# A change to a kernel

A Trainium2 kernel in raw Bass. Each change is traced through the code before it is run; then its result is given, and at the end why.

## The inputs

From the reference program:

~~~python
D_MODEL = 1024
BATCH = 1
SEQ = 512
DEPTH = 2
N_EVEN = (DEPTH + 1) // 2
N_ODD = DEPTH // 2
ALPHA = (2.0 * DEPTH) ** 0.25
BETA = (8.0 * DEPTH) ** -0.25
LN_EPS = 1e-5
NEG_INF = -1e30
D_S5 = D_MODEL // 2
S5_GROUP = 16
S5_GROUPS = D_S5 // S5_GROUP
S5_STATE = 64
DT_MIN = 0.001
DT_MAX = 0.1
D_CONV = D_MODEL // 2
CONV_WIDTH = 31
EVEN_IN = D_S5 + 2 * D_CONV
HEAD_DIM = 64
N_HEADS = D_MODEL // HEAD_DIM
N_KV_HEADS = 4
GQA = N_HEADS // N_KV_HEADS
CMP_LEN = 32
CMP_STRIDE = 16
SEL_LEN = 64
N_SELECT = 16
WINDOW = 512
Q_BLOCK = 64
FORCE_BONUS = 1e4
ROPE_THETA = 10000.0
Q_WIDTH = N_HEADS * HEAD_DIM
KV_WIDTH = N_KV_HEADS * HEAD_DIM
GATE_WIDTH = 3 * N_HEADS
ODD_IN = Q_WIDTH + 6 * KV_WIDTH + GATE_WIDTH
N_EXPERTS = 64
TOP_K = 8
D_EXPERT = D_MODEL // 4
D_SHARED = D_MODEL // 4
ROUTE_SCALE = 2.5
EXPERT_BLOCK = 128
kernel_name = "s5_conformer_nsa_moe_hybrid"
~~~

The reference program's inputs, by name, type and shape:

~~~text
x: float32 [1, 512, 1024]
ev_w_in: float32 [1, 1024, 1536]
ev_b_in: float32 [1, 1536]
s5_lam_re: float32 [1, 32, 64]
s5_lam_im: float32 [1, 32, 64]
s5_log_dt: float32 [1, 32]
s5_b_re: float32 [1, 32, 64, 16]
s5_b_im: float32 [1, 32, 64, 16]
s5_c_re: float32 [1, 32, 16, 64]
s5_c_im: float32 [1, 32, 16, 64]
s5_d: float32 [1, 32, 16]
s5_w_glu: float32 [1, 512, 512]
s5_b_glu: float32 [1, 512]
cv_w: float32 [1, 31, 512]
cv_b: float32 [1, 512]
cv_ln_g: float32 [1, 512]
cv_ln_b: float32 [1, 512]
ev_w_out: float32 [1, 1024, 1024]
od_w_in: float32 [1, 1024, 2608]
cmp_w_k: float32 [1, 32, 64, 64]
cmp_w_v: float32 [1, 32, 64, 64]
cmp_pe_k: float32 [1, 32, 64]
cmp_pe_v: float32 [1, 32, 64]
od_w_out: float32 [1, 1024, 1024]
ln1_g: float32 [2, 1024]
ln1_b: float32 [2, 1024]
ln2_g: float32 [2, 1024]
ln2_b: float32 [2, 1024]
router_w: float32 [2, 1024, 64]
router_b: float32 [2, 64]
ex_w_gate: float32 [2, 64, 1024, 256]
ex_w_up: float32 [2, 64, 1024, 256]
ex_w_down: float32 [2, 64, 256, 1024]
sh_w_gate: float32 [2, 1024, 256]
sh_w_up: float32 [2, 1024, 256]
sh_w_down: float32 [2, 256, 1024]
~~~

## The kernel

This version passes the check below. Parts that the changes do not touch are left out, as marked.

~~~python
from contextlib import ExitStack
import numpy as np
from concourse import mybir
from concourse.bass import IndirectOffsetOnAxis, ds
BF16 = mybir.dt.bfloat16
F32, F32R, U32, I32 = mybir.dt.float32, mybir.dt.float32r, mybir.dt.uint32, mybir.dt.int32
ALU, ACT, AX = mybir.AluOpType, mybir.ActivationFunctionType, mybir.AxisListType
class Names:
    pass
P = 128
SEQ, D, NT = 512, 1024, 4
KC = D // P
E, TOPK, DE = 64, 8, 256
HC = DE // P
ALPHA, EPS, ROUTE_SCALE = 4.0 ** 0.25, 1e-5, 2.5
HP = P // 2
STEPS, SLOTS = 3, 4
MIN_ROUNDS, MAX_ROUNDS = SEQ * TOPK // P // SLOTS, 31
# ... lines 19 to 21 left out
class Part:
    def __init__(self, nc, name):
        self.nc, self.name, self.stack, self.sems = nc, name, ExitStack(), []
    def __enter__(self):
        return self
    def __exit__(self, *exc):
        done = self.stack.__exit__(*exc)
        if exc[0] is None and self.sems:
            self.nc.clear_and_free_semaphores(self.sems)
            self.nc.all_engine_barrier()
        return done
    def sb(self, name, shape, dtype=F32):
        return self.stack.enter_context(self.nc.sbuf_tensor(f"{self.name}_{name}", shape, dtype))
    def ps(self, name, shape, dtype=F32):
        return self.stack.enter_context(self.nc.psum_tensor(f"{self.name}_{name}", shape, dtype))
    def sem(self, name):
        self.sems.append(self.nc.alloc_semaphore(f"{self.name}_{name}"))
        return self.sems[-1]
class Chain:
    def __init__(self, sem):
        self.sem, self.count = sem, 0
    def mark(self, instruction):
        instruction.then_inc(self.sem, 1)
        self.count += 1
        return self.count
    def link(self, engine, instruction):
        engine.wait_ge(self.sem, self.mark(instruction))
def emit_transposes(pe, x_sb, ident, banks, done, evacuated):
    for c in range(KC):
        if c >= 2:
            pe.wait_ge(evacuated[c % 2], c // 2)
        for i in range(NT):
            mm = pe.transpose(banks[c % 2][:, i * P:(i + 1) * P],
                              x_sb[:, i, :].rearrange("t (k c) -> t c k", c=KC)[:, c, :], ident)
        mm.then_inc(done, 1)
# ... lines 57 to 63 stand in the diff
        owner_id = s.sb("owner_id", [1, NBT], I32)
        last_round = s.sb("last_round", [E, 1], I32)
        per_slot = 2 * KC * DE + HC * D
        weights = s.sb("weights", [P, (SLOTS - 1) * per_slot])
        wide = g.wide[:].rearrange("p k d -> p (k d)")
        spaces = [weights[:, j * per_slot:(j + 1) * per_slot] for j in range(SLOTS - 1)] + [wide[:, 0:per_slot]]
# ... lines 70 to 88 left out
        scores, biased, rest, sel, gate, pos = [early[:, q * NT * E:(q + 1) * NT * E].rearrange("p (i e) -> p i e", i=NT) for q in range(6)]
        posT, selT, gateT = [early[0:E, 6 * NT * E + q * SEQ:6 * NT * E + (q + 1) * SEQ] for q in range(3)]
        flat_xgT = xgT[:].rearrange("p k t -> p (k t)")
        rw = flat_xgT[:, 0:KC * E].rearrange("p (c e) -> p c e", c=KC)
        gleft = flat_xgT[:, KC * E:KC * E + NT * NBT].rearrange("p (i b) -> p i b", i=NT)
        rb = s.sb("rb", [P, E])
        top = s.sb("top", [P, NT, 8])
# ... lines 96 to 98 left out
        nchunk = s.sb("nchunk", [E, 2])
        incl, excl = s.sb("incl", [E, 2]), s.sb("excl", [E, 2])
        need_a, need_all = s.sb("need_a", [E, 1]), s.sb("need_all", [E, 1])
        room, nsmall, small_no, excess = s.sb("room", [E, 1]), s.sb("nsmall", [E, 1]), s.sb("small_no", [E, 1]), s.sb("excess", [E, 1])
        spill_slot, spills, small_base = s.sb("spill_slot", [E, 1]), s.sb("spills", [E, 1]), s.sb("small_base", [E, 1])
        large, small, spilt = s.sb("large", [E, NBT]), s.sb("small", [E, NBT]), s.sb("spilt", [E, NBT])
        owner, ownbase, below = s.sb("owner", [E, NBT]), s.sb("ownbase", [E, NBT]), s.sb("below", [E, NBT])
# ... lines 106 to 113 stand in the diff
        nchunk_ready, incl_done, owner_ready = s.sem("nchunk_ready"), s.sem("incl_done"), s.sem("owner_ready")
        ids_done, below_ready, rank_done = s.sem("ids_done"), s.sem("below_ready"), s.sem("rank_done")
# ... lines 116 to 131 left out
        half_done, folded, summed, stored = s.sem("half_done"), s.sem("folded"), s.sem("summed"), s.sem("stored")
        adds = Chain(s.sem("adds"))
        dve_steps = Chain(s.sem("dve_steps"))
        block = s.stack.enter_context(nc.Block())
        def load_gu(sp, e, j):
            for k, src in enumerate((w["ex_w_gate"], w["ex_w_up"])):
                sp.dma_start(wgu[j][:, k], src[layer, ds(e, 1)].rearrange("o (p c) f -> p (o c) f", c=KC)).then_inc(gu_landed[j], 16)
        def load_dn(sp, e, j):
            sp.dma_start(wdn[j][:, :, :], w["ex_w_down"][layer, ds(e, 1)].rearrange("o (p c) n -> p (o c) n", c=HC)).then_inc(dn_landed[j], 16)
        def rounds(eng):
            eng.wait_ge(owners, 2)
            last = eng.value_load(last_round[0:1, 0:1], min_val=MIN_ROUNDS - 1, max_val=MAX_ROUNDS - 1)
# ... lines 144 to 157 left out
        def later(t, k, n):
# ... lines 159 to 172 stand in the diff
                load_gu(sp, e, j)
# ... lines 174 to 217 left out
            if out is None:
                sp.wait_ge(summed, 1)
                g.load_wide(sp, w["od_w_in_heads"].rearrange("(p c) f -> p c f", c=KC)[:, :, 0:D])
            else:
                for i in range(NT):
                    norm.wait_tile(sp, i)
# ... lines 224 to 226 left out
        def _(pool):
# ... lines 228 to 261 left out
            for t, last in rounds(pool):
                for k in range(STEPS):
                    if not last:
                        gather_next(t, k)
# ... lines 266 to 280 stand in the diff
                for k in range(a, b):
                    mm = pe.matmul(bG[:, :], g.xT[:, k, i * P:(i + 1) * P], sgu[:, :, k, :],
                                   start=(k == 0), stop=(k == KC - 1))
                if b == KC:
                    mm.then_inc(sh_gu_done, 1)
            def shared_transposes(i):
                pe.wait_ge(sh_hid_ready, i + 1)
                if i:
                    pe.wait_ge(sh_hidT_ready, i)
                for k in range(HC):
                    mm = pe.transpose(bH[:, k * P:(k + 1) * P],
                                      hid[:].rearrange("t (k c) -> t c k", c=HC)[:, k, :], c["ident"])
                mm.then_inc(sh_hidT_done, 1)
# ... lines 294 to 354 left out
            def down(t, k):
# ... lines 356 to 366 left out
                for half in range(2):
                    cols = slice(half * 512, (half + 1) * 512)
                    for n in range(HC):
                        if not paired(t, k):
                            mm = pe.matmul(bY[half][:, :], hidT[:, n, :], wdn[j][:, n, cols], start=(n == 0), stop=(n == HC - 1))
                        else:
                            for h in range(2):
# ... lines 374 to 382 stand in the diff
                    pe.matmul(bS[:, i * E:(i + 1) * E], c["ones"], sel[:, j, :], start=False, stop=(j == i - 1))
# ... lines 384 to 404 stand in the diff
                pe.matmul(bX[0][:, i * NBT:(i + 1) * NBT], posT[:, i * P:(i + 1) * P], owner[:], start=True, stop=False)
                pe.matmul(bX[0][:, i * NBT:(i + 1) * NBT], c["negones"][0:E, :], ownbase[:], start=False, stop=True)
                mm = pe.matmul(bX[1][:, i * NBT:(i + 1) * NBT], gateT[:, i * P:(i + 1) * P], owner[:], start=True, stop=True)
            mm.then_inc(tab_done, 1)
            pe.wait_ge(below_ready, 1)
# ... lines 410 to 424 stand in the diff
            shared_transposes(2)
            shared_gate_up(3, 0, 8)
            shared_down(2)
            shared_transposes(3)
# ... lines 429 to 449 left out
            for i in range(NT):
                if i >= 2:
                    pe.wait_ge(folded, i - 1)
                for r in range(ON_PE):
                    pe.wait_ge(landed[i][r // 2], 16)
                    for h in range(2):
                        mm = pe.matmul(bsum[i % 2][h][:, :], c["ident"], pieces[4 * i + r // 2][:, r % 2, h * 512:(h + 1) * 512],
                                       start=(r == 0), stop=(r == ON_PE - 1))
# ... lines 458 to 468 stand in the diff
                    act.wait_ge(sh_hid_ready, i)
                act.activation(sil[:], bG[:, 0:DE], ACT.Silu).then_inc(sh_silu_ready, 1)
            def shared_copy_hidden(i):
                act.wait_ge(sh_hidT_done, i + 1)
                if i:
                    act.wait_ge(sh_dn_done, i)
                act.activation(hidT[:].rearrange("p c t -> p (c t)"), bH[:, 0:DE], ACT.Copy).then_inc(sh_hidT_ready, 1)
            def copy_rows(t, k):
                act.wait_ge(xT_done, step_no(t, k) + 1)
                act.activation(xgT[:, 0:4, :].rearrange("p k t -> p (k t)"), bX[0][:, :], ACT.Copy).then_inc(xT_a, 1)
# ... lines 479 to 484 left out
            def copy_hidden(t, k):
                act.wait_ge(hidT_done, step_no(t, k) + 1)
                act.activation(hidT[:].rearrange("p c t -> p (c t)"), bH[:, 0:DE], ACT.Copy).then_inc(hidT_ready, 1)
            def scale(t, k):
# ... lines 489 to 491 left out
                if begun(uses(t, k)):
# ... lines 493 to 504 stand in the diff
            shared_copy_hidden(2)
            shared_silu(3)
            shared_copy_hidden(3)
# ... lines 508 to 513 left out
            for t, last in rounds(act):
                for k in range(STEPS):
                    copy_hidden(t, k)
                    if not last or k + 1 < STEPS:
                        silu(*later(t, k, 1))
                    if not last or k + 2 < STEPS:
                        copy_rows(*later(t, k, 2))
                    scale(t, k)
            for i in range(NT):
# ... lines 523 to 531 stand in the diff
                    dve.wait_ge(sh_hidT_done, i)
                dve.tensor_tensor(hid[:], sil[:], bG[:, DE:2 * DE], ALU.mult).then_inc(sh_hid_ready, 1)
            def shared_sum(i):
# ... lines 535 to 537 left out
                for h in range(2):
                    cols = slice(h * 512, (h + 1) * 512)
                    last = dve.scalar_tensor_tensor(g.x[:, i, cols], g.x[:, i, cols], ALPHA, bY[h][:, :],
                                                    ALU.mult, ALU.add)
                last.then_inc(acc_ready, 1)
            def one_hot(t, k):
# ... lines 544 to 546 left out
                if not paired(t, k):
                    dve.tensor_tensor(hot[:], c["slotno"].unsqueeze(1).to_broadcast([P, NT, P]),
                                      posb[:, :, ds(slot(t, k), 1)].to_broadcast([P, NT, P]), ALU.is_equal).then_inc(hot_ready, 1)
                else:
                    for h in range(2):
                        last = dve.tensor_tensor(hot2[h][:, :, HP * h:HP * h + HP], c["slotno"][:, 0:HP].unsqueeze(1).to_broadcast([P, NT, HP]),
                                                 posb[:, :, ds(slot(t, k) + h, 1)].to_broadcast([P, NT, HP]), ALU.is_equal)
                    last.then_inc(hot_ready, 1)
            def take_list(t, k):
# ... lines 556 to 560 left out
                dve.tensor_scalar(free1[:], bL[:, 9:10], 1.0, c["negtrash"], ALU.subtract, ALU.mult).then_inc(listed_ready, 1)
                dve.wait_ge(listed_ready, b + 1)
                dve.tensor_tensor(idx[k][:], listed[k][:, 0:2], free1[:].to_broadcast([P, 2]), ALU.add).then_inc(idx_ready, 1)
# ... lines 564 to 570 left out
            def copy_rows(t, k):
                dve.wait_ge(xT_done, step_no(t, k) + 1)
                dve.tensor_copy(xgT[:, 4:8, :].rearrange("p k t -> p (k t)"), bX[1][:, :]).then_inc(xT_v, 1)
# ... lines 574 to 579 left out
            def scale(t, k):
# ... lines 581 to 585 left out
                dve.tensor_scalar(y[k][:, 512:1024], bY[1][:, :], sgate[k][:, 0:1], None, ALU.mult).then_inc(y_v, 1)
# ... lines 587 to 601 stand in the diff
            dve.tensor_reduce(nchunk[:], over[:], AX.X, ALU.add).then_inc(nchunk_ready, 1)
            dve.tensor_tensor(pos.rearrange("p i e -> p (i e)"), bS[:, 0:NT * E],
                              sel.rearrange("p i e -> p (i e)"), ALU.mult).then_inc(pos_ready, 1)
            link(dve.tensor_tensor(gate, scores, sel, ALU.mult))
            link(dve.tensor_reduce(gsum[:], gate, AX.X, ALU.add))
            link(dve.reciprocal(ginv[:], gsum[:]))
            for i in range(NT):
                last = dve.tensor_scalar(gate[:, i, :], gate[:, i, :], ginv[:, i:i + 1], ROUTE_SCALE, ALU.mult, ALU.mult)
            last.then_inc(gate_ready, 1)
            dve.wait_ge(nchunk_ready, 1)
# ... lines 612 to 620 stand in the diff
            mark(dve.tensor_scalar(room[:], last_round[:], 1.0, 2.0, ALU.add, ALU.mult))
            dve.wait_ge(dve_steps.sem, dve_steps.count - 1)
            mark(dve.tensor_scalar(large[:], c["aslot"][0:E, :], excl[:, 0:1], None, ALU.is_ge))
# ... lines 624 to 630 stand in the diff
            link(dve.tensor_tensor(small[:], small[:], spilt[:], ALU.add))
            dve.tensor_tensor(owner[:], large[:], small[:], ALU.add).then_inc(owner_ready, 1)
# ... lines 633 to 639 stand in the diff
            dve.wait_ge(tt_done, 1)
# ... lines 641 to 646 stand in the diff
            dve.wait_ge(gate_hi, 1)
            link(dve.tensor_tensor(gleft, gates, entry[:, :, :, 6], ALU.subtract))
# ... lines 649 to 655 stand in the diff
            one_hot(0, 0)
# ... lines 657 to 693 left out
            for i in range(NT):
                dve.wait_ge(half_done, i + 1)
                for h in range(2):
                    cols = slice(h * 512, (h + 1) * 512)
                    last = adds.mark(dve.tensor_tensor(g.x[:, i, cols], g.x[:, i, cols], bsum[i % 2][h][:, :], ALU.add))
                dve.wait_ge(adds.sem, last)
                dve.sem_inc(folded, 1)
                for r in range(ON_PE, TOPK):
                    if r < TOPK - 1:
                        adds.link(dve, add_row(i, r))
                    else:
                        add_row(i, r).then_inc(summed, 1)
                dve.wait_ge(summed, i + 1)
# ... lines 707 to 743 left out
def make_wide(nc, g):
    g.wide = nc.alloc_sbuf_tensor("wide", [P, KC, D], F32)
    g.wide_landed = nc.alloc_semaphore("wide_landed")
    loads = []
    def load_wide(sp, source):
        loads.append(source)
# ... lines 750 to 776 stand in the diff
    def dve_tile(self, dve, i):
        for h in range(2):
            last = self.steps.mark(dve.bn_stats(self.stats[:, i, h, :], self.g.x[:, i, h * 512:(h + 1) * 512]))
        dve.wait_ge(self.steps.sem, last)
        dve.bn_aggr(self.mv[:, i, :], self.stats[:, i, :, :]).then_inc(self.mv_ready, 1)
        dve.wait_ge(self.mv_ready, i + 1)
        dve.scalar_tensor_tensor(self.g.x[:, i, :], self.g.x[:, i, :], self.mv[:, i, 0:1], self.gamma[:],
# ... lines 784 to 846 stand in the diff
LC = P // GS
NCH = SEQ // LC
NPAIR = (TAPS + 1) // 2
# ... lines 850 to 858 left out
NCOLS = COLS["ident2"][1]
# ... lines 860 to 874 left out
def even_mixer(nc, g, w, yT):
    with Part(nc, "even") as outer:
        e = Names()
        cols = outer.sb("cols", [P, NCOLS])
        e.cols = cols
# ... lines 880 to 893 left out
def even_in_project(nc, g, w, e):
    with Part(nc, "evin") as s:
# ... lines 896 to 904 left out
        bank = [s.ps(f"bank{k}", [P, 512]) for k in range(8)]
        win_landed = [s.sem(f"win_landed{k}") for k in range(3)]
        cols_loaded, bc_loaded, cleared, bdiag_ready = s.sem("cols_loaded"), s.sem("bc_loaded"), s.sem("cleared"), s.sem("bdiag_ready")
        xt_done, xt_a, xt_v = s.sem("xt_done"), s.sem("xt_copied_act"), s.sem("xt_copied_dve")
        done, u_ready, u_stored, u_moved = s.sem("product_done"), s.sem("u_ready"), s.sem("u_stored"), s.sem("u_moved")
# ... lines 910 to 914 left out
        dve_steps = Chain(s.sem("dve_steps"))
        col = e.col
        block = s.stack.enter_context(nc.Block())
# ... lines 918 to 941 left out
        def _(pool):
            pool.memset(e.bdiag[:], 0.0).then_inc(cleared, 1)
            for k in range(2):
                pool.memset(e.h2[k][:, :, 0:TAPS - 1], 0.0).then_inc(cleared, 1)
                pool.memset(e.h2[k][:, :, TAPS - 2 + SEQ], 0.0).then_inc(cleared, 1)
            pool.wait_ge(cleared, 5)
            pool.wait_ge(bc_loaded, 32)
            for q in range(2):
                for k in range(2):
                    pool.tensor_copy(e.bdiag[HP * q:HP * q + HP, :, k, GS * q:GS * q + GS], e.b[HP * q:HP * q + HP, k]).then_inc(bdiag_ready, 1)
# ... lines 952 to 1147 left out
        bY = [s.ps(f"bY{k}", [P, 512]) for k in range(4)]
        dve_steps = Chain(s.sem("dve_steps"))
# ... lines 1150 to 1155 left out
        block = s.stack.enter_context(nc.Block())
# ... lines 1157 to 1176 left out
        def _(pool):
            pool.memset(toep[:], 0.0).then_inc(cleared, 1)
            pool.memset(state[:, :, :, 0], 0.0).then_inc(padded, 1)
# ... lines 1180 to 1224 left out
        def _(act):
            for b in range(4):
                h, q = b // 2, b % 2
                act.wait_ge(y_done, h + 1)
                act.activation(ysb[:, G // 2 * h:G // 2 * (h + 1), :].rearrange("p (j q) k -> p q j k", q=2)[:, q],
                               bY[b][:, :].rearrange("p (j k) -> p j k", k=NCH), ACT.Copy).then_inc(y_copied, 1)
                if b == 1:
                    act.wait_ge(conv_done, 1)
                    act.activation(yT[:, CT, :], conv_bank[0][:, :], ACT.Identity, bias=col["cv_b"][:, 0:1]).then_inc(conv_copied, 1)
            for t in range(1, CT):
                act.wait_ge(conv_done, t + 1)
                act.activation(yT[:, CT + t, :], conv_bank[t][:, :], ACT.Identity, bias=col["cv_b"][:, t:t + 1]).then_inc(conv_copied, 1)
# ... lines 1237 to 1279 left out
        sq, std, rstd, eps = s.sb("sq", [P, CT, SEQ]), s.sb("std", [P, SEQ]), s.sb("rstd", [P, SEQ]), s.sb("eps", [P, 1])
        bank = [s.ps(f"bank{k}", [P, 512]) for k in range(4)]
# ... lines 1282 to 1284 left out
        mean_done, cen_ready, sq_ready, var_done, std_ready, rstd_ready, norm_ready = (
            s.sem("mean_done"), s.sem("cen_ready"), s.sem("sq_ready"), s.sem("var_done"), s.sem("std_ready"), s.sem("rstd_ready"), s.sem("norm_ready"))
        eps_ready = s.sem("eps_ready")
        col, uT = e.col, e.uT
        block = s.stack.enter_context(nc.Block())
        @block.sync
        def _(sp):
            sp.dma_start(wglu[:], w["s5_w_glu"][0].rearrange("(c p) f -> p c f", p=P)).then_inc(wglu_landed, 16)
            g.load_wide(sp, w["ev_w_out"][0].rearrange("(c p) n -> p c n", p=P))
# ... lines 1294 to 1376 left out
        bank = [s.ps(f"bank{k}", [P, 512]) for k in range(8)]
        landed = [s.sem(f"landed{k}") for k in range(2)]
        xt_done, xt_a, xt_v = s.sem("xt_done"), s.sem("xt_copied_act"), s.sem("xt_copied_dve")
        done, raw_ready, rot_done, turned_ready, roped = s.sem("product_done"), s.sem("raw_ready"), s.sem("rot_done"), s.sem("turned_ready"), s.sem("roped")
        v_done, v_ready, vc_ready = s.sem("v_done"), s.sem("v_ready"), s.sem("vc_ready")
        block = s.stack.enter_context(nc.Block())
# ... lines 1383 to 1387 left out
        def _(sp):
            src = w["od_w_in_heads"].rearrange("(p c) f -> p c f", c=KC)
            for k, (lo, hi) in enumerate(((KC_COL, KS_COL), (KS_COL, ODD_IN))):
                sp.dma_start(win[:, :, lo - KC_COL:hi - KC_COL], src[:, :, lo:hi]).then_inc(landed[k], 16)
            for k, name in enumerate(("cmp_w_k", "cmp_w_v")):
                for half in range(2):
                    sp.dma_start(a.cw[k][64 * half:64 * half + 64], w[name][0].rearrange("l d e -> d l e")).then_inc(a.cw_landed[k], 16)
            for k, name in enumerate(("kc", "vc")):
                sp.dma_start(a.kT[name][:, NP2, 0:CLEN], w["pe_columns"][:, k * CLEN:(k + 1) * CLEN]).then_inc(a.pe_landed, 16)
# ... lines 1397 to 1457 left out
        def _(dve):
            for k in range(1, KC, 2):
                dve.wait_ge(xt_done, k + 1)
                dve.tensor_copy(g.xT[:, k, :], bank[1][:, :]).then_inc(xt_v, 1)
            for n in range(NR):
                dve.wait_ge(raw_ready, n + 1)
                if n >= 2:
                    dve.wait_ge(roped, n - 1)
                dve.tensor_tensor(turned[:, n % 2, 0, :], raw[:, n % 2, :], g.c["cos"], ALU.mult)
                dve.wait_ge(rot_done, n + 1)
                dve.tensor_tensor(turned[:, n % 2, 1, :], bank[4 + n % 2][:, :], g.c["sin"], ALU.mult).then_inc(turned_ready, 1)
        @block.gpsimd
        def _(pool):
            for name in ("kc", "vc"):
                pool.memset(a.kT[name][:, NP2, CLEN:], 0.0)
            for n in range(NR):
                pool.wait_ge(turned_ready, n + 1)
                pool.tensor_tensor(roped_tiles[n][1], turned[:, n % 2, 0, :], turned[:, n % 2, 1, :], ALU.add).then_inc(roped, 1)
# ... lines 1476 to 1478 left out
        shift = s.sb("shift", [P, 2])
        vT = s.sb("vT", [P, NP2, 2 * 32])
        bank = [s.ps(f"bank{k}", [P, 512]) for k in range(3)]
        done, shift_ready, ready, vt_done, v_ready = (
            s.sem("products_done"), s.sem("shift_ready"), s.sem("ready"), s.sem("vt_done"), s.sem("v_ready"))
        cleared = s.sem("cleared")
        block = s.stack.enter_context(nc.Block())
        @block.gpsimd
        def _(pool):
            pool.memset(vT[:], 0.0).then_inc(cleared, 1)
            pool.memset(a.kcmp[:, :, NCMP:], 0.0).then_inc(cleared, 1)
# ... lines 1490 to 1507 left out
        def _(dve):
            dve.wait_ge(done, 1)
            for k in range(2):
                dve.tensor_copy(shift[:, k:k + 1], bank[k][:, NP2 * NCMP:NP2 * NCMP + 1]).then_inc(shift_ready, 1)
            dve.wait_ge(shift_ready, 2)
            dve.wait_ge(cleared, 2)
            for k, rows, out in ((0, slice(0, P), a.kcmp[:, :, 0:NCMP]), (1, slice(64, P), vT[0:64, :, 0:NCMP]),
                                 (1, slice(0, 64), vT[64:P, :, 32:32 + NCMP])):
                dve.tensor_scalar(out, bank[k][rows, 0:NP2 * NCMP].rearrange("p (u n) -> p u n", u=NP2),
                                  shift[rows, k:k + 1], None, ALU.add).then_inc(ready, 1)
            dve.wait_ge(vt_done, 1)
            dve.tensor_copy(a.vcmp[:].rearrange("n u d -> n (u d)"), bank[2][0:64, 0:NP2 * P]).then_inc(v_ready, 1)
def attention(nc, g, w, a, yT):
    units = 8 * NT
    with Part(nc, "att") as s:
# ... lines 1523 to 1533 left out
        inv_ready, coef_ready, scaled = s.sem("inv_ready"), s.sem("coef_ready"), s.sem("scaled")
# ... lines 1535 to 1537 left out
        block = s.stack.enter_context(nc.Block())
# ... lines 1539 to 1561 left out
        def _(sp):
            g.load_wide(sp, w["od_w_out_heads"].rearrange("(c p) n -> p c n", p=P))
# ... lines 1564 to 1678 left out
        def _(dve):
            def mask(n, hb):
                i, width = n % NT, (n % NT + 1) * P
                bank, half = (bSel, bWin)[hb // 2], hb % 2
                dve.tensor_tensor_reduce(prob[n % 3][:, hb, 0:width], bank[:, half, 0:width], g.c["causal"][:, (NT - 1 - i) * P:NT * P],
                                         1.0, 3e38, ALU.add, ALU.min, low[n % 2][:, hb:hb + 1]).then_inc(masked, 1)
# ... lines 1685 to 1707 left out
            def scale(n):
# ... lines 1709 to 1716 left out
                for hb in range(4):
                    dve.tensor_scalar(prob[n % 3][:, hb, 0:width], prob[n % 3][:, hb, 0:width], coef[n % 2][:, hb:hb + 1], None,
                                      ALU.mult).then_inc(scaled, 1)
# ... lines 1720 to 1742 left out
def program(nc, w, out, where):
    g = Names()
    g.h_dram = [nc.dram_tensor(f"h{layer}", (SEQ, D), F32, kind="Internal").ap() for layer in range(2)]
    g.y_dram = [nc.dram_tensor(f"y{layer}", (SEQ * TOPK, D), F32, kind="Internal").ap() for layer in range(2)]
    g.u_dram, g.y_s5_dram = (nc.dram_tensor(k, (DS5, LC, NCH), F32, kind="Internal").ap() for k in ("u_s5", "y_s5"))
    load_constants(nc, g, w["const_table"], where)
    g.x = nc.alloc_sbuf_tensor("x_sb", [P, NT, D], F32)
    g.xT = nc.alloc_sbuf_tensor("xT", [P, KC, SEQ], F32)
# ... lines 1751 to 1760 stand in the diff
def kernel(**inputs):
# ... lines 1762 to 1774 left out
~~~

## The check

Each version is built for the chip and then run in the instruction-level simulator with its race detector on. The run must end, and the outputs must be finite and agree with the reference within bounds. A version can fail by a data race, a semaphore race, a deadlock, NaN or inf, wrong values, a read of memory that it has not written, or a refusal by the build. The simulator fills memory that was never written with NaN and refuses most reads of bytes that still belong to an earlier tile. The race detector takes semaphore waits and drains, with what follows from them, as order. Queue order serves between TensorE's matmuls and transposes, except in the row-tile case below; on another engine it does not order a compute instruction's write after an earlier compute instruction's read, whatever the distance. It also counts as data races, when nothing orders them, two engines on one PSUM bank and 32-partition quadrant, reads included; two matmuls from different row tiles of one tiling mode into one bank and quadrant; and two Pool instructions in which different Q7 cores both read or both write the same 16 partitions, the cores being counted from each operand's start partition. A wait on an engine's compute instruction covers its earlier compute instructions. Most reads of SBUF or PSUM bytes last written under another tensor's name are refused, padding included.

## Change 1, to the kernel above

~~~diff
--- before.py
+++ after.py
@@ -57,7 +57,10 @@
 def moe_layer(nc, g, w, layer, out=None):
     with Part(nc, f"moe{layer}") as s:
         h_dram, y_dram = g.h_dram[layer], g.y_dram[layer]
-        norm = Norm(s, g, w["ln2_g"][layer], w["ln2_b"][layer], alone=True)
+        out_weights = g.wide_value()
+        scale_row, shift_row = s.sb("ln_g", [P, D]), s.sb("ln_b", [P, D])
+        norm1 = Norm(s, g, "ln1", w["ln1_g"][layer], w["ln1_b"][layer], scale_row, shift_row)
+        norm = Norm(s, g, "ln2", w["ln2_g"][layer], w["ln2_b"][layer], scale_row, shift_row)
         c = g.c
         posb = s.sb("posb", [P, NT, NBT + SLOTS])
         entry = s.sb("entry", [P, NT, NBT, NLIST], BF16)
@@ -106,8 +109,10 @@
         bank = [s.ps(f"bank{k}", [P, 512]) for k in range(8)]
         bX, bL, bG, bH, bY, bS = bank[0:2], bank[2], bank[3], bank[4], bank[5:7], bank[7]
         bsum = [bX, [bL, bS]]
+        bout = bank[3:7]
         ON_PE = 5
         loaded, shared_loaded, h_written = s.sem("router_loaded"), s.sem("shared_loaded"), s.sem("h_written")
+        out_done, added = s.sem("out_done"), s.sem("out_added")
         xt_done, xt_a, xt_v = s.sem("xt_done"), s.sem("xt_copied_act"), s.sem("xt_copied_dve")
         logits_done, scores_ready = s.sem("logits_done"), s.sem("scores_ready")
         sel_ready, gate_ready, pos_done, pos_ready = s.sem("sel_ready"), s.sem("gate_ready"), s.sem("pos_done"), s.sem("pos_ready")
@@ -159,14 +164,17 @@
             return t + (k + n) // STEPS, (k + n) % STEPS
         @block.sync
         def _(sp):
+            norm1.load(sp)
             sp.dma_start(rw, w["router_w"][layer].rearrange("(p c) e -> p c e", c=KC)).then_inc(loaded, 16)
             sp.dma_start(rb[:], w["router_b"][layer].partition_broadcast(P)).then_inc(loaded, 16)
             sp.dma_start(sgu[:, 0], w["sh_w_gate"][layer].rearrange("(p c) f -> p c f", c=KC)).then_inc(shared_loaded, 16)
             sp.dma_start(sgu[:, 1], w["sh_w_up"][layer].rearrange("(p c) f -> p c f", c=KC)).then_inc(shared_loaded, 16)
             sp.dma_start(sdn, w["sh_w_down"][layer].rearrange("(p c) n -> p c n", c=HC)).then_inc(shared_loaded, 16)
             for i in range(NT):
+                norm1.wait_tile(sp, i)
                 sp.dma_start(h_dram[i * P:(i + 1) * P, :], g.x[:, i, :]).then_inc(h_written, 16)
             norm.load(sp)
+            sp.wait_ge(out_done, 2 * NT)
             sp.wait_ge(owners, 2)
             for n, j in ((0, 3), (1, 0), (2, 1)):
                 e = sp.value_load(owner_id[0:1, n:n + 1], min_val=0, max_val=E - 1)
@@ -266,15 +274,31 @@
                     send(t, k)
         @block.tensor
         def _(pe):
-            emit_transposes(pe, g.x, c["ident"], bX, xt_done, (xt_a, xt_v))
-            pe.wait_ge(loaded, 32)
-            pe.wait_ge(xt_a, 4)
-            pe.wait_ge(xt_v, 4)
-            for i in range(NT):
+            def out_project(i, h):
+                n = 2 * i + h
+                if n >= 4:
+                    pe.wait_ge(added, n - 3)
                 for k in range(KC):
-                    mm = pe.matmul(bL[:, i * E:(i + 1) * E], g.xT[:, k, i * P:(i + 1) * P], rw[:, k, :],
+                    mm = pe.matmul(bout[n % 4][:, :], g.xT[:, k, i * P:(i + 1) * P], g.wide[:, k, h * 512:(h + 1) * 512],
                                    start=(k == 0), stop=(k == KC - 1))
-            mm.then_inc(logits_done, 1)
+                mm.then_inc(out_done, 1)
+            def x_transposes(i):
+                norm1.wait_tile(pe, i)
+                if i:
+                    pe.wait_ge(xt_a, i)
+                    pe.wait_ge(xt_v, i)
+                for n in range(KC):
+                    mm = pe.transpose(bX[n // 4][:, (n % 4) * P:(n % 4 + 1) * P],
+                                      g.x[:, i, :].rearrange("t (k c) -> t c k", c=KC)[:, n, :], c["ident"])
+                mm.then_inc(xt_done, 1)
+            def logits(i):
+                pe.wait_ge(loaded, 32)
+                pe.wait_ge(xt_a, i + 1)
+                pe.wait_ge(xt_v, i + 1)
+                for k in range(KC):
+                    mm = pe.matmul(bS[:, 0:E] if i == NT - 1 else bL[:, i * E:(i + 1) * E], g.xT[:, k, i * P:(i + 1) * P], rw[:, k, :],
+                                   start=(k == 0), stop=(k == KC - 1))
+                mm.then_inc(logits_done, 1)
             def shared_gate_up(i, a, b):
                 if a == 0 and i:
                     pe.wait_ge(sh_hid_ready, i)
@@ -374,9 +398,28 @@
                                 mm = pe.matmul(bY[half][HP * h:HP * h + HP, :], hidT[:, n, HP * h:HP * h + HP], wdn[2 + h][:, n, cols],
                                                start=(n == 0), stop=(n == HC - 1))
                 mm.then_inc(dn_done, 1)
+            pe.wait_ge(g.wide_landed, out_weights)
+            out_project(0, 0)
+            out_project(0, 1)
+            out_project(1, 0)
+            x_transposes(0)
+            out_project(1, 1)
+            logits(0)
+            out_project(2, 0)
+            x_transposes(1)
+            out_project(2, 1)
+            logits(1)
+            out_project(3, 0)
+            x_transposes(2)
+            out_project(3, 1)
+            logits(2)
             pe.wait_ge(shared_loaded, 48)
+            pe.wait_ge(added, 2 * NT - 3)
             shared_gate_up(0, 0, 4)
-            pe.wait_ge(sel_ready, 1)
+            x_transposes(3)
+            logits(3)
+            shared_gate_up(0, 4, 8)
+            pe.wait_ge(sel_ready, 2)
             for i in range(NT):
                 pe.matmul(bS[:, i * E:(i + 1) * E], c["upto"], sel[:, i, :], start=True, stop=(i == 0))
                 for j in range(i):
@@ -384,21 +427,23 @@
             for i in range(NT):
                 mm = pe.matmul(bS[0:E, 256:257], sel[:, i, :], c["ones"][:, 0:1], start=(i == 0), stop=(i == NT - 1))
             mm.then_inc(pos_done, 1)
-            shared_gate_up(0, 4, 6)
+            shared_gate_up(1, 0, 2)
             pe.wait_ge(nchunk_ready, 1)
-            pe.matmul(bH[0:E, 260:262], c["upto"][0:E, 0:E], nchunk[:], start=True, stop=True)
-            pe.matmul(bH[0:E, 264:266], c["ones"][0:E, 0:E], nchunk[:], start=True, stop=True).then_inc(incl_done, 1)
-            shared_gate_up(0, 6, 8)
+            pe.wait_ge(added, 2 * NT)
+            pe.matmul(bY[0][0:E, 260:262], c["upto"][0:E, 0:E], nchunk[:], start=True, stop=True)
+            pe.matmul(bY[0][0:E, 264:266], c["ones"][0:E, 0:E], nchunk[:], start=True, stop=True).then_inc(incl_done, 1)
+            shared_gate_up(1, 2, 4)
             pe.wait_ge(pos_ready, 1)
             pe.wait_ge(gate_ready, 1)
             for i in range(NT):
                 pe.transpose(bX[0][0:E, i * P:(i + 1) * P], pos[:, i, :], c["ident"])
                 mm = pe.transpose(bX[1][0:E, i * P:(i + 1) * P], gate[:, i, :], c["ident"])
             mm.then_inc(tt_done, 1)
+            shared_transposes(0)
             pe.wait_ge(owner_ready, 1)
             pe.matmul(bS[0:1, 300:300 + NBT], c["rowno"][0:E, 0:1], owner[:], start=True, stop=True)
             pe.matmul(bS[0:E, 0:NBT], c["upto"][0:E, 0:E], owner[:], start=True, stop=True).then_inc(ids_done, 1)
-            shared_gate_up(1, 0, 4)
+            shared_gate_up(1, 4, 8)
             pe.wait_ge(owner_ready, 2)
             pe.wait_ge(tt_ready, 3)
             for i in range(NT):
@@ -410,15 +455,13 @@
             for i in range(NT):
                 mm = pe.matmul(bL[:, i * NBT:(i + 1) * NBT], selT[:, i * P:(i + 1) * P], below[:], start=True, stop=True)
             mm.then_inc(rank_done, 1)
-            shared_gate_up(1, 4, 8)
-            shared_transposes(0)
             shared_down(0)
             shared_transposes(1)
+            shared_gate_up(2, 0, 4)
             pe.wait_ge(tables, TABLES)
             slot_list(-1, 2)
-            shared_gate_up(2, 0, 4)
+            shared_gate_up(2, 4, 8)
             slot_list(0, 0)
-            shared_gate_up(2, 4, 8)
             shared_down(1)
             rows_transposes(-1, 2)
             slot_list(0, 1)
@@ -458,11 +501,21 @@
                 mm.then_inc(half_done, 1)
         @block.scalar
         def _(act):
-            for k in range(0, KC, 2):
-                act.wait_ge(xt_done, k + 1)
-                act.activation(g.xT[:, k, :], bX[0][:, :], ACT.Copy).then_inc(xt_a, 1)
-            act.wait_ge(logits_done, 1)
-            act.activation(scores.rearrange("p i e -> p (i e)"), bL[:, 0:NT * E], ACT.Sigmoid).then_inc(scores_ready, 1)
+            def copy_x(i):
+                act.wait_ge(xt_done, i + 1)
+                act.activation(g.xT[:, 0:4, i * P:(i + 1) * P], bX[0][:, :].rearrange("p (k t) -> p k t", k=4), ACT.Copy).then_inc(xt_a, 1)
+            norm1.act_tile(act, 0)
+            copy_x(0)
+            norm1.act_tile(act, 1)
+            copy_x(1)
+            norm1.act_tile(act, 2)
+            copy_x(2)
+            norm1.act_tile(act, 3)
+            copy_x(3)
+            for a, b in ((0, NT - 1), (NT - 1, NT)):
+                act.wait_ge(logits_done, b)
+                made = bS[:, 0:E] if a else bL[:, 0:b * E]
+                act.activation(scores[:, a:b, :].rearrange("p i e -> p (i e)"), made, ACT.Sigmoid).then_inc(scores_ready, 1)
             def shared_silu(i):
                 act.wait_ge(sh_gu_done, i + 1)
                 if i:
@@ -493,12 +546,12 @@
                     act.wait_ge(scattered[k], 16 * uses(t, k))
                 act.activation(y[k][:, 0:512], bY[0][:, :], ACT.Copy, scale=sgate[k][:, 0:1]).then_inc(y_a, 1)
             shared_silu(0)
+            shared_copy_hidden(0)
+            shared_silu(1)
             act.wait_ge(tab_done, 1)
             act.activation(entry[:, :, :, 6], bX[1][:, 0:NT * NBT].rearrange("p (i b) -> p i b", i=NT), ACT.Copy).then_inc(gate_hi, 1)
             act.wait_ge(rank_done, 1)
             act.activation(entry[:, :, :, 5], bL[:, 0:NT * NBT].rearrange("p (i b) -> p i b", i=NT), ACT.Copy).then_inc(tables, 1)
-            shared_silu(1)
-            shared_copy_hidden(0)
             shared_copy_hidden(1)
             shared_silu(2)
             copy_rows(-1, 2)
@@ -523,9 +576,23 @@
                 norm.act_tile(act, i)
         @block.vector
         def _(dve):
-            for k in range(1, KC, 2):
-                dve.wait_ge(xt_done, k + 1)
-                dve.tensor_copy(g.xT[:, k, :], bX[1][:, :]).then_inc(xt_v, 1)
+            def add_out(i, h):
+                n, cols = 2 * i + h, slice(h * 512, (h + 1) * 512)
+                dve.wait_ge(out_done, n + 1)
+                dve.scalar_tensor_tensor(g.x[:, i, cols], g.x[:, i, cols], ALPHA, bout[n % 4][:, :],
+                                         ALU.mult, ALU.add).then_inc(added, 1)
+            def copy_x(i):
+                dve.wait_ge(xt_done, i + 1)
+                dve.tensor_copy(g.xT[:, 4:8, i * P:(i + 1) * P], bX[1][:, :].rearrange("p (k t) -> p k t", k=4)).then_inc(xt_v, 1)
+            norm1.dve_begin(dve)
+            for i in range(NT):
+                add_out(i, 0)
+                if i:
+                    copy_x(i - 1)
+                add_out(i, 1)
+                dve.wait_ge(added, 2 * i + 2)
+                norm1.dve_tile(dve, i)
+            copy_x(NT - 1)
             def shared_hidden(i):
                 dve.wait_ge(sh_silu_ready, i + 1)
                 if i:
@@ -587,15 +654,18 @@
             link = lambda ins: dve_steps.link(dve, ins)
             mark = dve_steps.mark
             dve.wait_ge(loaded, 32)
-            dve.wait_ge(scores_ready, 1)
-            link(dve.tensor_tensor(biased, scores, rb[:].unsqueeze(1).to_broadcast([P, NT, E]), ALU.add))
-            for i in range(NT):
-                last = mark(dve.max(top[:, i, :], biased[:, i, :]))
-            dve.wait_ge(dve_steps.sem, last)
-            for i in range(NT):
-                last = mark(dve.match_replace(rest[:, i, :], top[:, i, :], biased[:, i, :], -3e38))
-            dve.wait_ge(dve_steps.sem, last)
-            dve.tensor_tensor(sel, rest, biased, ALU.not_equal).then_inc(sel_ready, 1)
+            for a, b in ((0, NT - 1), (NT - 1, NT)):
+                dve.wait_ge(scores_ready, 1 if a == 0 else 2)
+                link(dve.tensor_tensor(biased[:, a:b, :], scores[:, a:b, :], rb[:].unsqueeze(1).to_broadcast([P, b - a, E]), ALU.add))
+                for i in range(a, b):
+                    last = mark(dve.max(top[:, i, :], biased[:, i, :]))
+                dve.wait_ge(dve_steps.sem, last)
+                for i in range(a, b):
+                    last = mark(dve.match_replace(rest[:, i, :], top[:, i, :], biased[:, i, :], -3e38))
+                dve.wait_ge(dve_steps.sem, last)
+                dve.tensor_tensor(sel[:, a:b, :], rest[:, a:b, :], biased[:, a:b, :], ALU.not_equal).then_inc(sel_ready, 1)
+            shared_hidden(0)
+            dve.wait_ge(sel_ready, 2)
             dve.wait_ge(pos_done, 1)
             link(dve.tensor_copy(cnt[:], bS[0:E, 256:257]))
             link(dve.tensor_scalar(over[:].rearrange("e v k -> e (v k)"), c["thresholds"][0:E, :], cnt[:, 0:1], None, ALU.is_lt))
@@ -612,9 +682,9 @@
             mark(dve.tensor_tensor(nsmall[:], nchunk[:, 1:2], nchunk[:, 0:1], ALU.subtract))
             mark(dve.tensor_scalar(small_base[:], nchunk[:, 0:1], float(P), None, ALU.mult))
             dve.wait_ge(incl_done, 1)
-            mark(dve.tensor_copy(incl[:], bH[0:E, 260:262]))
-            mark(dve.tensor_scalar(need_a[:], bH[0:E, 264:265], -2.5, 0.5, ALU.add, ALU.mult))
-            link(dve.tensor_scalar(need_all[:], bH[0:E, 265:266], -3.5, 0.25, ALU.add, ALU.mult))
+            mark(dve.tensor_copy(incl[:], bY[0][0:E, 260:262]))
+            mark(dve.tensor_scalar(need_a[:], bY[0][0:E, 264:265], -2.5, 0.5, ALU.add, ALU.mult))
+            link(dve.tensor_scalar(need_all[:], bY[0][0:E, 265:266], -3.5, 0.25, ALU.add, ALU.mult))
             mark(dve.tensor_tensor(excl[:], incl[:], nchunk[:], ALU.subtract))
             dve.tensor_tensor(last_round[:], need_a[:], need_all[:], ALU.max).then_inc(owners, 1)
             dve.wait_ge(owners, 1)
@@ -624,7 +694,7 @@
             link(dve.tensor_tensor(small_no[:], excl[:, 1:2], excl[:, 0:1], ALU.subtract))
             mark(dve.tensor_tensor(excess[:], small_no[:], room[:], ALU.subtract))
             link(dve.scalar_tensor_tensor(large[:], c["aslot"][0:E, :], incl[:, 0:1], large[:], ALU.is_lt, ALU.mult))
-            mark(dve.tensor_tensor(spill_slot[:], excess[:], bH[0:E, 264:265], ALU.add))
+            mark(dve.tensor_tensor(spill_slot[:], excess[:], bY[0][0:E, 264:265], ALU.add))
             mark(dve.tensor_scalar(spills[:], excess[:], 0.0, nsmall[:, 0:1], ALU.is_ge, ALU.mult))
             link(dve.tensor_scalar(small[:], c["bslot"][0:E, :], small_no[:, 0:1], nsmall[:, 0:1], ALU.is_equal, ALU.mult))
             link(dve.tensor_scalar(spilt[:], c["aslot"][0:E, :], spill_slot[:, 0:1], spills[:, 0:1], ALU.is_equal, ALU.mult))
@@ -633,7 +703,6 @@
             link(dve.tensor_scalar(ownbase[:], c["aslot"][0:E, :], excl[:, 0:1], float(P), ALU.subtract, ALU.mult))
             link(dve.tensor_tensor(ownbase[:], ownbase[:], large[:], ALU.mult))
             dve.scalar_tensor_tensor(ownbase[:], small[:], small_base[:, 0:1], ownbase[:], ALU.mult, ALU.add).then_inc(owner_ready, 1)
-            shared_hidden(0)
             dve.wait_ge(ids_done, 1)
             dve.tensor_copy(owner_id[0:1, :], bS[0:1, 300:300 + NBT]).then_inc(owners, 1)
             dve.tensor_copy(below[:], bS[0:E, 0:NBT]).then_inc(below_ready, 1)
@@ -641,6 +710,7 @@
             dve.tensor_copy(posT, bX[0][0:E, :]).then_inc(tt_ready, 1)
             dve.tensor_copy(gateT, bX[1][0:E, :]).then_inc(tt_ready, 1)
             dve.tensor_scalar(selT, bX[0][0:E, :], 0.5, None, ALU.is_gt).then_inc(tt_ready, 1)
+            shared_hidden(1)
             dve.wait_ge(tab_done, 1)
             dve.tensor_copy(posb[:, :, 0:NBT], bX[0][:, 0:NT * NBT].rearrange("p (i b) -> p i b", i=NT)).then_inc(tables, 1)
             gates = bX[1][:, 0:NT * NBT].rearrange("p (i b) -> p i b", i=NT)
@@ -649,7 +719,6 @@
             link(dve.tensor_copy(entry[:, :, :, 7], gleft))
             link(dve.tensor_tensor(gleft, gleft, entry[:, :, :, 7], ALU.subtract))
             dve.tensor_copy(entry[:, :, :, 8], gleft).then_inc(tables, 1)
-            shared_hidden(1)
             dve.wait_ge(tables, TABLES)
             one_hot(-1, 2)
             take_list(-1, 2)
@@ -750,27 +819,24 @@
         sp.dma_start(g.wide[:], source).then_inc(g.wide_landed, 16)
     def wait_wide(pe):
         pe.wait_ge(g.wide_landed, 16 * len(loads))
-    g.load_wide, g.wait_wide = load_wide, wait_wide
+    def wide_value():
+        return 16 * len(loads)
+    g.load_wide, g.wait_wide, g.wide_value = load_wide, wait_wide, wide_value
 class Norm:
-    def __init__(self, s, g, gamma, beta, alone=False):
-        self.g, self.alone = g, alone
-        self.gamma, self.beta = s.sb("ln_g", [P, D]), s.sb("ln_b", [P, D])
+    def __init__(self, s, g, tag, gamma, beta, scale, shift):
+        self.g, self.gamma, self.beta = g, scale, shift
         self.gamma_dram, self.beta_dram = gamma, beta
-        self.stats, self.mv = s.sb("ln_stats", [P, NT, 2, 6]), s.sb("ln_mv", [P, NT, 2])
-        self.std, self.rstd, self.eps = s.sb("ln_std", [P, NT]), s.sb("ln_rstd", [P, NT]), s.sb("ln_eps", [P, 1])
-        self.loaded, self.eps_ready = s.sem("ln_loaded"), s.sem("ln_eps_ready")
-        self.mv_ready, self.std_ready, self.rstd_ready = s.sem("ln_mv_ready"), s.sem("ln_std_ready"), s.sem("ln_rstd_ready")
-        self.centred, self.scaled = s.sem("ln_centred"), s.sem("ln_scaled")
-        self.done, self.last_done = s.sem("ln_done"), s.sem("ln_last_done")
-        self.steps = Chain(s.sem("ln_dve_steps"))
+        self.stats, self.mv = s.sb(f"{tag}_stats", [P, NT, 2, 6]), s.sb(f"{tag}_mv", [P, NT, 2])
+        self.std, self.rstd, self.eps = s.sb(f"{tag}_std", [P, NT]), s.sb(f"{tag}_rstd", [P, NT]), s.sb(f"{tag}_eps", [P, 1])
+        self.loaded, self.eps_ready = s.sem(f"{tag}_loaded"), s.sem(f"{tag}_eps_ready")
+        self.mv_ready, self.std_ready, self.rstd_ready = s.sem(f"{tag}_mv_ready"), s.sem(f"{tag}_std_ready"), s.sem(f"{tag}_rstd_ready")
+        self.centred, self.done = s.sem(f"{tag}_centred"), s.sem(f"{tag}_done")
+        self.steps = Chain(s.sem(f"{tag}_dve_steps"))
     def load(self, sp):
         sp.dma_start(self.gamma[:], self.gamma_dram.partition_broadcast(P)).then_inc(self.loaded, 16)
         sp.dma_start(self.beta[:], self.beta_dram.partition_broadcast(P)).then_inc(self.loaded, 16)
     def wait_tile(self, engine, i):
-        if i < NT - 1:
-            engine.wait_ge(self.done, i + 1)
-        else:
-            engine.wait_ge(self.last_done, 1)
+        engine.wait_ge(self.done, i + 1)
     def dve_begin(self, dve):
         dve.memset(self.eps[:], EPS).then_inc(self.eps_ready, 1)
         dve.wait_ge(self.loaded, 32)
@@ -784,63 +850,14 @@
                                  ALU.subtract, ALU.mult).then_inc(self.centred, 1)
         dve.wait_ge(self.std_ready, i + 1)
         dve.reciprocal(self.rstd[:, i:i + 1], self.std[:, i:i + 1]).then_inc(self.rstd_ready, 1)
-        if self.alone or i == NT - 1:
-            dve.wait_ge(self.centred, i + 1)
-            dve.wait_ge(self.rstd_ready, i + 1)
-            dve.scalar_tensor_tensor(self.g.x[:, i, :], self.g.x[:, i, :], self.rstd[:, i:i + 1], self.beta[:],
-                                     ALU.mult, ALU.add).then_inc(self.done if i < NT - 1 else self.last_done, 1)
+        dve.wait_ge(self.centred, i + 1)
+        dve.wait_ge(self.rstd_ready, i + 1)
+        dve.scalar_tensor_tensor(self.g.x[:, i, :], self.g.x[:, i, :], self.rstd[:, i:i + 1], self.beta[:],
+                                 ALU.mult, ALU.add).then_inc(self.done, 1)
     def act_tile(self, act, i):
         act.wait_ge(self.eps_ready, 1)
         act.wait_ge(self.mv_ready, i + 1)
         act.activation(self.std[:, i:i + 1], self.mv[:, i, 1:2], ACT.Sqrt, bias=self.eps[:, 0:1]).then_inc(self.std_ready, 1)
-        if i < NT - 1 and not self.alone:
-            act.wait_ge(self.centred, i + 1)
-            act.wait_ge(self.rstd_ready, i + 1)
-            act.activation(self.g.x[:, i, :], self.g.x[:, i, :], ACT.Copy, scale=self.rstd[:, i:i + 1]).then_inc(self.scaled, 1)
-    def pool_tile(self, pool, i):
-        if i < NT - 1:
-            pool.wait_ge(self.loaded, 32)
-            pool.wait_ge(self.scaled, i + 1)
-            pool.tensor_tensor(self.g.x[:, i, :], self.g.x[:, i, :], self.beta[:], ALU.add).then_inc(self.done, 1)
-def out_project_norm(nc, name, g, yT, gamma, beta):
-    with Part(nc, name) as s:
-        norm = Norm(s, g, gamma, beta)
-        bank = [s.ps(f"bank{k}", [P, 512]) for k in range(4)]
-        done, summed = s.sem("product_done"), s.sem("summed")
-        block = s.stack.enter_context(nc.Block())
-        @block.sync
-        def _(sp):
-            norm.load(sp)
-        @block.tensor
-        def _(pe):
-            g.wait_wide(pe)
-            for n in range(2 * NT):
-                i, h = n // 2, n % 2
-                if n >= 4:
-                    pe.wait_ge(summed, n - 3)
-                for k in range(KC):
-                    mm = pe.matmul(bank[n % 4][:, :], yT[:, k, i * P:(i + 1) * P], g.wide[:, k, h * 512:(h + 1) * 512],
-                                   start=(k == 0), stop=(k == KC - 1))
-                mm.then_inc(done, 1)
-        @block.vector
-        def _(dve):
-            norm.dve_begin(dve)
-            for i in range(NT):
-                for h in range(2):
-                    n, cols = 2 * i + h, slice(h * 512, (h + 1) * 512)
-                    dve.wait_ge(done, n + 1)
-                    dve.scalar_tensor_tensor(g.x[:, i, cols], g.x[:, i, cols], ALPHA, bank[n % 4][:, :],
-                                             ALU.mult, ALU.add).then_inc(summed, 1)
-                dve.wait_ge(summed, 2 * i + 2)
-                norm.dve_tile(dve, i)
-        @block.scalar
-        def _(act):
-            for i in range(NT):
-                norm.act_tile(act, i)
-        @block.gpsimd
-        def _(pool):
-            for i in range(NT):
-                norm.pool_tile(pool, i)
 DS5, G, GS, NS = 512, 32, 16, 64
 TAPS, CT = 31, 4
 NJ = G * NS // P
@@ -1751,10 +1768,8 @@
     make_wide(nc, g)
     g.ident_loaded, g.consts_loaded, g.x_loaded = (nc.alloc_semaphore(k) for k in ("ident_loaded", "consts_loaded", "x_loaded"))
     even_mixer(nc, g, w, g.xT)
-    out_project_norm(nc, "out0", g, g.xT, w["ln1_g"][0], w["ln1_b"][0])
     moe_layer(nc, g, w, 0)
     odd_mixer(nc, g, w, g.xT)
-    out_project_norm(nc, "out1", g, g.xT, w["ln1_g"][1], w["ln1_b"][1])
     moe_layer(nc, g, w, 1, out[0])
 AS_THEY_ARE = ["x", "ev_w_in", "s5_w_glu", "ev_w_out", "cmp_w_k", "cmp_w_v", "ln1_g", "ln1_b", "ln2_g", "ln2_b", "router_w",
                "router_b", "ex_w_gate", "ex_w_up", "ex_w_down", "sh_w_gate", "sh_w_up", "sh_w_down"]
~~~

### Trace

1. Hunks in diff order.
 - `moe_layer` head: `norm1` and `norm` share `scale_row`, `shift_row`; `out_weights` is saved.
 - Declarations: `bout = bank[3:7]`, semaphores `out_done`, `added`.
 - SP: loads norm1, waits on its tiles before each `h_dram` store, and waits `out_done` 8 before expert loads.
 - PE: `out_project`, `x_transposes`, `logits`; new order; running counts move from `bH` to `bY[0]`.
 - ACT: `copy_x`, sigmoid in two parts, earlier `shared_copy_hidden(0)` and `shared_silu(1)`.
 - DVE: `add_out`, norm1, `copy_x`, routing in two parts, moved `shared_hidden`.
 - `Norm` loses its Pool path; `out_project_norm` and its calls go.

2. Does PE wait for the right `g.wide` load? `out_weights = g.wide_value()` runs before the blocks are traced, so it is 16 times the loads issued by earlier Parts. The layer's own `load_wide` is appended later by SP, behind `sp.wait_ge(summed, 1)`, so it cannot help meet the wait. PE has `pe.wait_ge(g.wide_landed, out_weights)`. The value is exact.

3. Is `g.wide` overwritten too early? `spaces[3]` is `wide[:, 0:6144]`, filled by the first expert load (n=0, j=3). SP waits `out_done` 8, which PE reaches at `out_project(3, 1)`, and a wait covers earlier PE work. What the omitted lines place in wide columns 6144 to 8191, if anything, is not shown; the printed `early` needs 1536 + 1536 = 3072 columns and does not fit there.

4. Are the shared norm rows reloaded while norm1 reads them? SP runs `norm1.wait_tile(sp, i)` for i = 0..3 before `norm.load(sp)`. `done` 4 is the last norm1 instruction on DVE, and every reader of gamma and beta is earlier. The two norms have separate `loaded` semaphores, each waited at 32.

5. Does `copy_x` overwrite mixer output in `g.xT` that is still needed? For i=0 it writes columns 0:128 after `xt_done` 1. PE issued `out_project(0,0)` and `(0,1)` before `x_transposes(0)`. The Trainium skill's TensorE page says matmuls start and complete in program order, so both reads are over. `out_project(1,1)` reads 128:256, disjoint. For i=3, transposes follow `(3,1)`. Each block is consumed before it is replaced.

6. Trips for deadlock.
 - PE issues n=0,1,2, then waits norm1 `done` 1. DVE has `added` 2 and runs tile 0; ACT gives `std_ready` with no PE need.
 - DVE does `add_out(1,0)` on `out_done` 3, then `copy_x(0)`. PE issues n=3 and waits `xt_a` 1, `xt_v` 1: both come.
 - Middle: n=4 waits `added` 1; `x_transposes(1)` needs `done` 2, from `out_done` 4, already given. n=5 waits `added` 2; `logits(1)` needs `copy_x(1)`, after `add_out(2,0)` on `out_done` 5.
 - Last: n=6 waits `added` 3, `x_transposes(2)` needs tile 2 from `out_done` 6, n=7 waits `added` 4, `logits(2)` needs `copy_x(2)` after `out_done` 7. `x_transposes(3)` needs `out_done` 8, already counted; `copy_x(3)` ends the DVE loop. No cycle arises.

7. PSUM reuse. `bout[n % 4]` is bG, bH, bY[0], bY[1]. Reuse at n waits `added` n-3, exactly the add that read n-4. `shared_gate_up(0,0,4)` enters bG after `added` 5, which is n=4's read. The counts enter `bY[0]` after `added` 8. `bH` next takes `shared_transposes(0)`, after that same wait. The PSUM page warns that two engines in one bank and quadrant collide even at different columns; the DVE reads of n=6 and n=7 are in banks 5 and 6 while PE works in bank 3.

8. bX, bL and bS. `x_transposes(i)` waits `xt_a` and `xt_v` i before refilling bX; position transposes follow `logits(3)`, which waited both at 4. Logits 0..2 go to bL columns 0:192; ACT reads them at `logits_done` 3 while `logits(3)` writes bank 7. PE writes positions to bS after `sel_ready` 2, which depends on `scores_ready` 2. An open bG group across `x_transposes(3)` shares no bank with it, so its `has_written` bits survive.

9. Values and operands. The x transpose takes `c=KC`, so slice n is d = 8p + n, matching `"(p c) e -> p c e"` for `rw`. Outputs 0..3 land in bX[0], 4..7 in bX[1]; both copies view [P,4,128]. The add has one PSUM input. `b - a` is 3, then 1, in the broadcast.

10. Routing on DVE. Each part waits its own `scores_ready`, and its writes cover disjoint i ranges. `dve.wait_ge(sel_ready, 2)` precedes the reads of `sel`. ACT order gives `scores_ready` 2, then `shared_silu(0)`; PE finished `shared_gate_up(0,4,8)` before waiting `sel_ready`, so `shared_hidden(0)` can run before `pos_done`.

11. Later reordering. PE's `shared_gate_up(1,0,2)` waits `sh_hid_ready` 1, given by step 10. DVE's `spill_slot` reads `bY[0]`, and `owner_ready` follows it; PE's `shared_down(0)` comes after `owner_ready` 2. `shared_copy_hidden(0)` waits `sh_hidT_done` 1, issued before the owner waits. `shared_silu(1)` needs `sh_gu_done` 2, given before PE waits `owner_ready` 2. DVE's `shared_hidden(1)` then precedes its `tab_done` wait, and PE's tables need only `tt_ready` 3, which is earlier. ACT's `tab_done` wait is behind `shared_silu(1)`, already satisfiable. `gate_hi` still separates the ACT and DVE reads of bX[1]. All three queues advance.

12. Norm and space. Every `done` increment is now DVE's, after `centred` and `rstd_ready` waits, so `wait_tile` needs one threshold. The rows are the same two tensors; growth is a few hundred bytes of statistics. Removed Pool work leaves no Pool writer of `g.x` in the printed code. The waits in `shared_sum` and the Pool body are in omitted lines.

13. Forecast: no fault follows from the printed lines. The riskiest new access is the expert load into `wide` after the projection, closed by `sp.wait_ge(out_done, 2 * NT)`. The remaining doubt is in omitted aliases and waits. A pass is expected.

Verdict before the run: it passes the check (chance of passing: 80 in 100).

### Result

The version passed the check. It also gave the right result on a Trainium2 chip.

## Why change 1 passed

A near version failed with a data race:

~~~text
PsumBankConflict: PSUM bank conflict (core 0): PE WRITE(moe0_bank4) and the earlier DVE READ(moe0_bank4) both use PSUM bank 4, partitions 0-31, and nothing orders them: the earlier instruction is DVE instruction #230 and engine PE is only synchronized with DVE instructions through #225.
Prior Instruction I-3152 : DVE TensorScalarPtr out=[dt.float32@moe0_need_all_set:[[1, 64], [1, 1]]] in=[dt.float32@moe0_bank4_set+265:[[512, 64], [1, 1]], -3.5, 0.25] op0=AluOpType.add reverse0=False op1=AluOpType.mult reverse1=False apply_transpose=False is_tensor_scalar_addr=False is_scalar_tensor_tensor=False is_tensor_tensor_scan=False negate_second_output=False  update:S[moe0_dve_steps]++1
[cut]
~~~

From that version to this one:

~~~diff
--- before.py
+++ after.py
@@ -430,6 +430,7 @@
             shared_gate_up(1, 0, 2)
             pe.wait_ge(nchunk_ready, 1)
-            pe.matmul(bH[0:E, 260:262], c["upto"][0:E, 0:E], nchunk[:], start=True, stop=True)
-            pe.matmul(bH[0:E, 264:266], c["ones"][0:E, 0:E], nchunk[:], start=True, stop=True).then_inc(incl_done, 1)
+            pe.wait_ge(added, 2 * NT)
+            pe.matmul(bY[0][0:E, 260:262], c["upto"][0:E, 0:E], nchunk[:], start=True, stop=True)
+            pe.matmul(bY[0][0:E, 264:266], c["ones"][0:E, 0:E], nchunk[:], start=True, stop=True).then_inc(incl_done, 1)
             shared_gate_up(1, 2, 4)
             pe.wait_ge(pos_ready, 1)
@@ -439,5 +440,4 @@
                 mm = pe.transpose(bX[1][0:E, i * P:(i + 1) * P], gate[:, i, :], c["ident"])
             mm.then_inc(tt_done, 1)
-            pe.wait_ge(added, 2 * NT)
             shared_transposes(0)
             pe.wait_ge(owner_ready, 1)
@@ -683,7 +683,7 @@
             mark(dve.tensor_scalar(small_base[:], nchunk[:, 0:1], float(P), None, ALU.mult))
             dve.wait_ge(incl_done, 1)
-            mark(dve.tensor_copy(incl[:], bH[0:E, 260:262]))
-            mark(dve.tensor_scalar(need_a[:], bH[0:E, 264:265], -2.5, 0.5, ALU.add, ALU.mult))
-            link(dve.tensor_scalar(need_all[:], bH[0:E, 265:266], -3.5, 0.25, ALU.add, ALU.mult))
+            mark(dve.tensor_copy(incl[:], bY[0][0:E, 260:262]))
+            mark(dve.tensor_scalar(need_a[:], bY[0][0:E, 264:265], -2.5, 0.5, ALU.add, ALU.mult))
+            link(dve.tensor_scalar(need_all[:], bY[0][0:E, 265:266], -3.5, 0.25, ALU.add, ALU.mult))
             mark(dve.tensor_tensor(excl[:], incl[:], nchunk[:], ALU.subtract))
             dve.tensor_tensor(last_round[:], need_a[:], need_all[:], ALU.max).then_inc(owners, 1)
@@ -695,5 +695,5 @@
             mark(dve.tensor_tensor(excess[:], small_no[:], room[:], ALU.subtract))
             link(dve.scalar_tensor_tensor(large[:], c["aslot"][0:E, :], incl[:, 0:1], large[:], ALU.is_lt, ALU.mult))
-            mark(dve.tensor_tensor(spill_slot[:], excess[:], bH[0:E, 264:265], ALU.add))
+            mark(dve.tensor_tensor(spill_slot[:], excess[:], bY[0][0:E, 264:265], ALU.add))
             mark(dve.tensor_scalar(spills[:], excess[:], 0.0, nsmall[:, 0:1], ALU.is_ge, ALU.mult))
             link(dve.tensor_scalar(small[:], c["bslot"][0:E, :], small_no[:, 0:1], nsmall[:, 0:1], ALU.is_equal, ALU.mult))
~~~

The riskiest place is the PSUM bank of the running counts. DVE reads them in `incl`, `need_a` and `need_all`, then in `spill_slot`. This change moves `shared_transposes(0)`, which writes `bH`, ahead of `pe.wait_ge(owner_ready, 1)`. The counts therefore go to `bY[0]`, entered after `pe.wait_ge(added, 2 * NT)`. That bank's next printed PE write is `shared_down(0)`, after `pe.wait_ge(owner_ready, 2)`; `owner_ready` is incremented after `spill_slot` on DVE.

The near version kept the counts in `bH`, bank 4. Before `shared_transposes(0)` PE had waited only for `gate_ready` and earlier DVE work. From the gate loop's last instruction, `nsmall`, `small_base`, `incl`, `need_a`, `need_all` are five on: #225 to #230, as the message says. The printed part does not name the PE write, but it is a transpose of `shared_transposes(0)`: between `pe.wait_ge(gate_ready, 1)` and `pe.wait_ge(owner_ready, 1)` nothing else on PE writes `bH`. Its `added` wait covers DVE work only up to the last `add_out`.

The deciding rule is in the message, and the Trainium skill's PSUM page agrees: two engines on one bank and quadrant need an order, whatever the columns. In the kernel before the change, `shared_transposes(0)` stood after both `owner_ready` waits, which protected `bH`. The near version on a chip: not run.

The trace in hindsight. The forecast was right. Step 11 decided it: `spill_slot` reads `bY[0]`, `owner_ready` follows, and `shared_down(0)` comes after `owner_ready` 2. Step 7 gives the other half, the entry to `bY[0]` after `added` 8, but does not test the count reads against `shared_transposes(0)`.

Step 11 is false in "PE's tables need only `tt_ready` 3": the code also has `pe.wait_ge(owner_ready, 2)`. DVE issues that increment before `shared_hidden(1)`, so no cycle follows.

The other numbers recount correctly: 6144 columns per slot, 3072 for `early`, `added` 5 for n=4. Steps 3 and 12 left aliases in `wide`, the waits of `shared_sum` and the Pool body open; the pass shows no fault from them.

To carry over. When a PE write to a PSUM bank is moved earlier past a wait, list every DVE read still pending in that bank and find the wait that PE performs after the last of them; a wait on an older increment does not cover later reads.
